# A change to a kernel

A Trainium2 kernel in raw Bass. Each change is traced through the code before it is run; then its result is given, and at the end why.

## The inputs

From the reference program:

~~~python
D_MODEL = 1024
BATCH = 1
SEQ = 512
DEPTH = 2
N_MIXERS = 3
POOL_WINDOWS = (2, 4, 8, 16)
POOL_GROUPS = len(POOL_WINDOWS)
POOL_GROUP_DIM = D_MODEL // POOL_GROUPS
SGU_CHUNK = 128
SGU_WIDTH = D_MODEL
SGU_HEAD_DIM = 128
SGU_HEADS = SGU_WIDTH // SGU_HEAD_DIM
MLA_HEADS = 16
MLA_Q_LORA = 256
MLA_KV_LORA = 128
MLA_NOPE = 128
MLA_ROPE = 64
MLA_V = 128
ROPE_THETA = 10000.0
Q_BLOCK = 128
D_FF = 4 * D_MODEL
RMS_EPS = 1e-6
LN_EPS = 1e-5
MAX_POS_OFFSET = 4096
N_POOL_LAYERS = len(range(0, DEPTH, N_MIXERS))
N_SGU_LAYERS = len(range(1, DEPTH, N_MIXERS))
N_MLA_LAYERS = len(range(2, DEPTH, N_MIXERS))
DEPTH_2 = 1
HEAD_DIM = 64
D_ATTN = D_MODEL // 2
D_RWKV = D_MODEL - D_ATTN
N_Q_HEADS = D_ATTN // HEAD_DIM
N_KV_HEADS = max(1, N_Q_HEADS // 4)
Q_PER_KV = N_Q_HEADS // N_KV_HEADS
D_KV = N_KV_HEADS * HEAD_DIM
WINDOW = 128
BLOCK = 128
N_BUCKETS = 32
MAX_DISTANCE = 128
N_RWKV_HEADS = D_RWKV // HEAD_DIM
LORA_DECAY = 64
LORA_ICLR = 64
LORA_GATE = 128
def setup_inputs(seed=0):
    out = dict(first_inputs(seed))
    for name, value in second_inputs(seed + 1).items():
        if name != "x":
            out[name + "_2"] = value
    return out
def setup_inputs(seed=0):
    import zlib
    import numpy as np
    out = dict(_drawn_inputs(seed))
    spreads = {}
    factors = {'sgu_ln_g': 2.818,
     'sgu_ln_b': 8.0,
     'norm_mix_post_2': 3.461,
     'norm_ffn_pre_2': 3.413,
     'norm_ffn_post_2': 4.987,
     'sinks_2': 8.0,
     'ln_x_g_2': 4.145,
     'ln_x_b_2': 4.465,
     'conv_b_2': 3.446}
    for name, (base, spread) in spreads.items():
        noise = np.random.default_rng([zlib.crc32(name.encode()), seed]).standard_normal(out[name].shape)
        drawn = base * np.exp(spread * noise) if base else spread * noise
        out[name] = __import__('jax').numpy.asarray(drawn.astype(out[name].dtype))
    for name, factor in factors.items():
        out[name] = (out[name] * factor).astype(out[name].dtype)
    return out
~~~

## The kernel

This version passes the check below. Parts that the changes do not touch are left out, as marked.

~~~python
import math
from contextlib import ExitStack
import numpy as np
import concourse.bass as bass
from concourse import mybir
F32 = mybir.dt.float32
FR = mybir.dt.float32r
ACT = mybir.ActivationFunctionType
ALU = mybir.AluOpType
AX = mybir.AxisListType.X
P = 128
D = 1024
# ... lines 13 to 57 left out
    at = np.arange(P + 16)[None, :]
# ... lines 59 to 74 left out
SLABS = {"mlp0": 0, "sgu_in": 41, "sgu_out": 49, "mlp1": 53, "proj": 94, "w_out": 104, "ffn": 108}
N_SLABS = 168
GROUPS = {"mlp0": 0, "sgu_in": 10, "sgu_out": 14, "mlp1": 16, "proj": 26, "w_out": 31, "ffn": 33}
# ... lines 78 to 114 left out
    earlier = [r for r in range(s) if raw_slot(r) == raw_slot(s)]
# ... lines 116 to 123 left out
    return sum(count for (q, j), count in ADA1_UNITS.items() if stage_slab("mlp0", q, j) <= s)
# ... lines 125 to 135 left out
    count = {"act": 0, "dve": 0}
# ... lines 137 to 165 left out
WIDE_EMPTIED = [(WIDE_EMPTIER[name], sum(WIDE_EMPTIER[n] == WIDE_EMPTIER[name] for n, _ in WIDE[:x + 1]))
                for x, (name, _) in enumerate(WIDE)]
ADA_ORDER = (2, 0, 3, 1, 4, 5, 6, 8, 7, 9, 10, 11)
ADA_SLOT = (0, 1, 2, 3, 0, 2, 1, 3, 0, 2, 1, 3)
ADA1_LOADS = 24
ADA_SUMMED = (4,) * 4 + (1,) * 6 + (8,) * 2
ADA_STEPS = [m + (1 < m < 8) for m in ADA_SUMMED]
# ... lines 173 to 185 stand in the diff
MILESTONE = {name: n + 1 for names in MILESTONES.values() for n, name in enumerate(names)}
MILESTONE_OF = {name: engine for engine, names in MILESTONES.items() for name in names}
class Sems:
    def __init__(self, nc):
        self.nc, self.handles = nc, {}
    def __call__(self, name):
        if name in MILESTONE_OF:
            name = f"{MILESTONE_OF[name]}_milestone"
# ... lines 194 to 199 stand in the diff
    def on(self, ins):
        ins.then_inc(self.sem, 1)
        self.n += 1
        return self.n
class Quartered:
    def __init__(self, place, tmp, stage, between=None, raw_more=None):
# ... lines 206 to 228 left out
class Places:
    def __init__(self, nc):
        def keep(name, shape, dt=F32):
            return nc.alloc_sbuf_tensor(name, shape, dt)
        self.xT = keep("xT", [P, DT, T])
# ... lines 234 to 237 left out
        self.gain = keep("gain", [P, 48])
        self.rstd_diag = keep("rstd_diag", [P, 4, P])
        self.rstd_rows = keep("rstd_rows", [P, 4])
        self.scale_rows = keep("scale_rows", [P, 2, 4])
        self.tmp = keep("tmp", [P, 2, T])
        self.sink = keep("sink", [P, 8])
        self.c_act = keep("c_act", [P, DT])
        self.mean_ones = keep("mean_ones", [P, P])
        self.ones = keep("ones", [P, P])
        self.eps = keep("eps", [P, 3])
# ... lines 248 to 250 left out
        self.bank = nc.alloc_psum_tensor("bank", [P, 8, 512], F32)
        def stage(to, side=None):
# ... lines 253 to 263 left out
        ring = rings(0)
# ... lines 265 to 284 left out
        self.h_hi = place("h_hi", [P, DT, T], FR)
        self.h_lo = place("h_lo", [P, DT, T], FR)
# ... lines 287 to 296 left out
        self.sq_c = place("sq_c", [P, 4, T])
# ... lines 298 to 302 left out
        self.g_hi = place("g_hi", [P, DT, T], FR)
        self.g_lo = place("g_lo", [P, DT, T], FR)
# ... lines 305 to 316 left out
        self.scale = place("scale", [P, T])
# ... lines 318 to 339 left out
        self.bias = place_brief("bias", [P, 8, 256])
# ... lines 341 to 357 left out
        self.rows = place_s("rows", [P, 2, 3, 2, 2, 64])
# ... lines 359 to 377 left out
        w_hi = place("w_hi1", [P, 2, 4, 512], FR)
# ... lines 379 to 387 left out
        ring = rings(2)
# ... lines 389 to 393 left out
        self.conv = place("conv", [P, 2, T])
        s.close()
# ... lines 396 to 401 stand in the diff
        self.x_rows2 = self.xT[:, :, :].rearrange("p (n k) t -> p n (k t)", n=4)
        self.post_g, self.pre_g = (self.bT[:, 2 * q:2 * q + 2].rearrange("p i t -> p (i t)") for q in range(2))
        self.first_rstd = self.rstd_diag[:, :, :].rearrange("p j t -> p (j t)")
    def ring(self, s):
        hi, lo = self.rings[0 if s < SLABS["w_out"] else 1 if s < SLABS["ffn"] else 2]
        slot = s % 2 if s < SLABS["w_out"] else (s - SLABS["w_out"]) % 2
        return hi[slot], lo[slot]
# ... lines 409 to 422 left out
    def modv(self, layer, part, k):
        a = 54 * layer + 8 * part + k
        return self.mod[:, a:a + 1]
LAST_APART = (NORM_MIX1, NORM_MLP1)
LAST_ORDER = ((0, 0), (0, 1), (0, 2), (0, 3), (1, 2), (1, 3), (1, 0), (1, 1))
def additions(norm):
    return 6 if norm in LAST_APART else 7
def added(norm, k):
    return "dve_added", sum(additions(n) for n in ADDED_ON_DVE[:ADDED_ON_DVE.index(norm)]) + k
# ... lines 432 to 516 left out
        slot, place, before = raw_slot(s), m.raw_place(s), raw_before(s)
        if s in (4, 5):
            sy.wait_ge(sem("normed_lo"), 8)
            sy.wait_ge(sem("x_moved"), 16)
        elif slot >= 2 and s == SLABS["mlp1"] + slot:
            sy.wait_ge(sem("slab_used"), SLABS["mlp1"])
# ... lines 523 to 525 left out
            sy.wait_ge(sem("hi_made"), before + 1)
            sy.wait_ge(sem("lo_made"), before + 1)
# ... lines 528 to 547 left out
            sy.wait_ge(sem("hi_made"), stage_slab("mlp0", 3, 0))
            sy.wait_ge(sem("lo_made"), stage_slab("mlp0", 3, 0))
# ... lines 550 to 558 left out
def tensor_program(te, t, m, sem):
    bank, ident, ones = m.bank, m.ident, m.ones
    halves = [slice(0, 64), slice(64, 128)]
    def in_halves(out, stationary, moving, start, stop):
        for rr in halves:
            mm = te.matmul(out[rr], stationary[:, rr], moving, start=start, stop=stop, skip_group_check=True)
        return mm
    def emptied(group, n):
        engine, count = EMPTIED[group][n]
        te.wait_ge(sem(f"{engine}_emptied"), count)
    def slab(s, group, hi, lo, first, last, before_k=None, before_n=None, weights_stationary=True, k_outer=False, after_n=None, before_tile=None, after_k=None, b=0):
        w_hi, w_lo = m.ring(s)
        te.wait_ge(sem("hi_made"), s + 1)
        te.wait_ge(sem("lo_made"), s + 1)
        order = [(n, k) for k in range(4) for n in range(4)] if k_outer else [(n, k) for n in range(4) for k in range(4)]
        for n, k in order:
# ... lines 575 to 581 left out
            if weights_stationary:
                three = ((w_hi[:, k, tile], hi[:, k]), (w_hi[:, k, tile], lo[:, k]),
                         (w_lo[:, k, tile], hi[:, k]))
            else:
                three = ((hi[:, k, tile], w_hi[:, k]), (hi[:, k, tile], w_lo[:, k]),
# ... lines 587 to 593 stand in the diff
                after_n(n)
            if after_k and n == 3 and k < 3:
                after_k(k)
        mm.then_inc(sem("slab_used"), 1)
    def product(stage, q, name, block, b, before, start=True):
        s = product_slab(stage, q, name)
        st, slot = m.quartered[stage], BLOCK_SLOT[block.partition("_")[0]]
        w_hi, w_lo = m.ring(s)
        te.wait_ge(sem("hi_made"), s + 1)
        te.wait_ge(sem("lo_made"), s + 1)
        te.wait_ge(sem("block_hi"), block_count(stage, q, block))
        te.wait_ge(sem("block_lo"), block_count(stage, q, block))
        for n in range(2):
            before(n)
            tile = slice(P * n, P * n + P)
            for k in range(4):
                hi, lo = st.hi[:, slot, k, tile], st.lo[:, slot, k, tile]
                for j, (x, w) in enumerate(((hi, w_hi), (hi, w_lo), (lo, w_hi))):
                    mm = te.matmul(bank[:, b + n], x, w[:, k], start=start and k == 0 and j == 0, stop=k == 3 and j == 2,
                                   skip_group_check=True)
            if n == 0 and (stage, q, name) == ("ffn", 3, "a22"):
                mm.then_inc(sem("tile_full"), 1)
        mm.then_inc(sem("slab_used"), 1)
    def products(stage, q, last_group):
        def updated(q, name):
            def before(n):
# ... lines 620 to 633 left out
    def keep_busy(s, times, b=6):
        w_hi = m.ring(s)[0]
        te.wait_ge(sem("hi_made"), s + 1)
        for _ in range(times):
            te.matmul(bank[:, b], w_hi[:, 0, 0:P], w_hi[:, 0], start=True, stop=True)
    def norm_mean(norm, squares):
        name, count = added(norm, additions(norm))
        te.wait_ge(sem(name), count)
        apart = norm in LAST_APART
        for j in range(4):
            mm = in_halves(bank[:, 4, j:j + 1], squares[:, 3, P * j:P * j + P], m.mean_ones[:, 0:1], j == 0, not apart)
        if apart:
            te.wait_ge(sem("squared"), 8 * norm + 8)
            for j in range(4):
                mm = in_halves(bank[:, 4, j:j + 1], squares[:, 0, P * j:P * j + P], m.mean_ones[:, 0:1], False, True)
        mm.then_inc(sem("meaned"), 1)
    def norm_spread(norm):
        te.wait_ge(sem("diag_made"), norm + 1)
# ... lines 652 to 659 stand in the diff
        mm = te.transpose(bank[:, 7, P * j:P * j + P], m.vec_rows[:, j], ident)
    mm.then_inc(sem("vec_turned"), 1)
    te.wait_ge(sem("bands_in"), 16)
    te.wait_ge(sem("set_up"), MILESTONE["set_up"])
    te.matmul(bank[:, 4, 0:64].rearrange("p (g t) -> p g t", g=4), ones[:, :], m.bands[:, 0, :, 0:16],
              start=True, stop=True).then_inc(sem("band_summed"), 1)
# ... lines 666 to 678 left out
    def ada_rows(i):
        slot = ADA_SLOT[i]
        if i == 0:
            te.wait_ge(sem("silu_made"), MILESTONE["silu_made"])
# ... lines 683 to 686 left out
        for k in range(first, 8):
            strip = slice(32 * (k % 4), 32 * (k % 4) + 32)
            mm = te.matmul(bank[strip, 6 + i % 2], m.c_wide[:, k], m.ada_ring[:, slot, k], start=k < first + 4, stop=k >= 4,
                           skip_group_check=True)
# ... lines 691 to 741 left out
    te.wait_ge(sem("rel_masked"), MILESTONE["rel_masked"])
    te.wait_ge(sem("band_sums_copied"), MILESTONE["band_sums_copied"])
    te.matmul(bank[0:8, 4, 0:384], m.rel[:, :], m.buckets[:, :], start=True, stop=True).then_inc(sem("looked_up"), 1)
# ... lines 745 to 753 left out
    te.wait_ge(sem("table_made"), MILESTONE["table_made"])
# ... lines 755 to 758 left out
    mm.then_inc(sem("meaned"), 1)
# ... lines 760 to 769 left out
    def mlp(layer, norm):
# ... lines 771 to 782 left out
        for q in range(4):
            for g in range(2):
                group, s = g0 + 2 * q + g, stage_slab(stage, q, 2 * g)
                starting = layer == 0 and q + g == 0
                for k in range(2):
                    def before_n(n):
# ... lines 789 to 794 left out
                    def before_k(kk):
                        normed(norm, 4 * k + kk)
                    def after_n(n):
                        if q == plain and g == 0:
                            for o in turned.get((k, n), ()):
                                rows_back(layer, o)
# ... lines 801 to 808 stand in the diff
            if q < plain:
                products(stage, q, g0 + 2 * q + 1)
        for g in range(2):
            group, s = g0 + 8 + g, stage_slab(stage, plain, 4 + 2 * g)
            for k in range(2):
                def before_n(n):
                    emptied(group - 1, n)
                def before_k(kk):
                    te.wait_ge(sem("u_hi_made"), 8 * layer + 4 * k + kk + 1)
                    te.wait_ge(sem("u_lo_made"), 8 * layer + 4 * k + kk + 1)
                def after_n(n):
# ... lines 820 to 843 left out
    def two_slabs(name, g, hi, lo, before_k=None, weights_stationary=True, k_outer=False, beside=None):
        group, s = GROUPS[name] + g, SLABS[name] + 2 * g
        for k in range(2):
            def before_n(n):
                emptied(group - 1, n)
            def wait_k(kk):
                before_k(4 * k + kk)
            def after_n(n):
                if beside:
                    beside(k, n)
            slab(s + k, group, hi[:, 4 * k:4 * k + 4], lo[:, 4 * k:4 * k + 4], k == 0, k == 1,
                 wait_k if before_k else None, before_n, weights_stationary, k_outer and k == 0, after_n)
            after_n(3)
# ... lines 857 to 863 stand in the diff
            for q in range(2):
                mm = te.matmul(bank[:, 6 + q], ones[0:1, :], m.bs_row[0:1, 512 * q:512 * q + 512], start=True, stop=True)
            mm.then_inc(sem("bs_spread"), 1)
        elif (k, n) == (1, 1):
            te.wait_ge(sem("ws_masked"), MILESTONE["ws_masked"])
            te.wait_ge(sem("bs_copied"), MILESTONE["bs_copied"])
            for q in range(2):
                mm = te.matmul(bank[:, 6 + q], ones[:, :], m.wsT[:, 4 * q:4 * q + 4].rearrange("p h t -> p (h t)"), start=True, stop=True)
            mm.then_inc(sem("ws_summed"), 1)
# ... lines 873 to 891 left out
    two_slabs("sgu_in", 2, m.h_hi, m.h_lo)
    two_slabs("sgu_in", 3, m.h_hi, m.h_lo, beside=first_heads)
    ada1_sum(ADA1_LOADS)
# ... lines 895 to 906 stand in the diff
        te.wait_ge(sem("second_added"), 7)
        for j in range(4):
            mm = in_halves(bank[:, 4, 4 + j:5 + j], m.first_rstd[:, P * j:P * j + P], m.mean_ones[:, 0:1], True, True)
        mm.then_inc(sem("second_meaned"), 1)
    def scale_spread():
        te.wait_ge(sem("scale_diag"), MILESTONE["scale_diag"])
        te.matmul(m.rstd_bank, ones[:, :], m.first_rstd, start=True, stop=True).then_inc(sem("scale_spread"), 1)
    def first_spread():
        te.wait_ge(sem("scale_copied"), MILESTONE["scale_copied"])
# ... lines 916 to 921 left out
        te.wait_ge(sem("first_copied"), MILESTONE["first_copied"])
        for i in range(4):
            mm = te.matmul(bank[:, 4 + i], m.lora[0:64, P * i:P * i + P], m.zT[0:64, 0], start=True, stop=True)
        mm.then_inc(sem("decay_full"), 1)
    def rates():
        te.wait_ge(sem("decay_copied"), MILESTONE["decay_copied"])
        for i in range(4):
            mm = te.matmul(bank[:, 4 + i], m.lora[64:128, P * i:P * i + P], m.zT[64:128, 0], start=True, stop=True)
        mm.then_inc(sem("rates_full"), 1)
    def key_norms():
        te.wait_ge(sem("keys_squared"), MILESTONE["keys_squared"])
        te.wait_ge(sem("rates_copied"), MILESTONE["rates_copied"])
# ... lines 934 to 939 left out
        te.wait_ge(sem("key_norms_spread"), MILESTONE["key_norms_spread"])
# ... lines 941 to 959 left out
        group, s = GROUPS["proj"] + place, SLABS["proj"] + 2 * place
# ... lines 961 to 1018 left out
        tok = slice(P * j, P * j + P)
# ... lines 1020 to 1026 left out
        tok = slice(P * j, P * j + P)
# ... lines 1028 to 1072 left out
        b, at = s_at[c]
# ... lines 1074 to 1109 left out
        b, at = s_at[c]
        te.wait_ge(sem("pt_made"), u + 1)
        before = 2 * u if c else 2 * (u - 2) + 1
# ... lines 1113 to 1206 left out
        group, s = GROUPS["w_out"] + g, SLABS["w_out"] + 2 * g
# ... lines 1208 to 1231 left out
        w_hi, w_lo = m.ring(s)
        te.wait_ge(sem("hi_made"), s + 1)
        te.wait_ge(sem("lo_made"), s + 1)
# ... lines 1235 to 1248 left out
        mm.then_inc(sem("slab_used"), 1)
# ... lines 1250 to 1268 left out
def scalar_program(se, t, m, sem):
    bank = m.bank
# ... lines 1271 to 1276 left out
    def split_to(until):
        for s in range(made["slabs"], min(until + 1, N_SLABS)):
            stage, q, product = product_of(s)
            if product in ("s1", "s3"):
                se.wait_ge(sem("raw_added"), 64 * quarter(stage, q) + (32 if product == "s1" else 64))
            elif product in SUMMED_HERE:
                se.wait_ge(sem("sum_made"), 2 * quarter(stage, q) + (1 if product == "s2" else 2))
            else:
                se.wait_ge(sem(f"raw_in{raw_slot(s)}"), 32 * raw_loads(s))
            if s >= 2:
                se.wait_ge(sem("slab_used"), s - 1)
            se.activation(m.ring(s)[0], m.raw_place(s), ACT.Copy).then_inc(sem("hi_made"), 1)
            made["slabs"] = s + 1
    def emptied(group, n):
        engine, count = EMPTIED[group][n]
        se.wait_ge(sem(f"{engine}_emptied"), count)
    def full(last_slab, group, n):
        if n < 3:
            se.wait_ge(sem("tile_full"), 3 * group + n + 1)
        else:
            se.wait_ge(sem("slab_used"), last_slab + 1)
    def square(norm, k, src, squares):
        if k >= 4:
            name, count = added(norm, k - 3)
            se.wait_ge(sem(name), count)
        place = squares[:, (k - 1) % 3] if k else squares[:, 3]
        se.activation(place, src, ACT.Square).then_inc(sem("squared"), 1)
    def root(norm):
        se.wait_ge(sem("meaned"), norm + 1)
# ... lines 1306 to 1312 stand in the diff
                ins = se.activation(hi[:, k], m.tmp[:, k % 2], ACT.Copy)
            ins.then_inc(sem("normed_hi"), 1)
    se.dma_start(m.bands[:, :, :, :].rearrange("p b g t -> p (b g t)"), t["bands"]).then_inc(sem("bands_in"), 16)
    se.wait_ge(sem("vec_ready"), MILESTONE["vec_ready"])
    se.activation(m.c_act[:, :], m.vec[:, VEC_AT["c"]:VEC_AT["c"] + 8], ACT.Silu)
    se.activation(m.c_wide[:, :, 0], m.vec[:, VEC_AT["c"]:VEC_AT["c"] + 8], ACT.Silu).then_inc(sem("silu_made"), 1)
    se.wait_ge(sem("set_up"), MILESTONE["set_up"])
# ... lines 1320 to 1324 left out
    se.activation(m.x_ms[:, :], m.x_ms[:, :], ACT.Sqrt, scale=1.0 / D, bias=m.eps[:, 0:1]).then_inc(sem("x_rooted"), 1)
# ... lines 1326 to 1328 left out
    se.wait_ge(sem("band_summed"), MILESTONE["band_summed"])
    se.activation(m.band_sums[:, :, :].rearrange("p g t -> p (g t)"), bank[:, 4, 0:64], ACT.Copy).then_inc(sem("band_sums_copied"), 1)
# ... lines 1331 to 1335 left out
            se.wait_ge(sem("looked_up"), MILESTONE["looked_up"])
            se.activation(m.table[:, :], bank[0:8, 4, 0:384], ACT.Copy).then_inc(sem("table_made"), 1)
# ... lines 1338 to 1348 left out
            se.wait_ge(sem("slab_used"), product_slab(stage, q, {"t3": "s1", "t4": "a11"}[name]) + 1)
        elif q:
            se.wait_ge(sem("slab_used"), product_slab(stage, q - 1, "a22") + 1)
# ... lines 1352 to 1365 left out
    def mlp(layer, norm, next_norm, h_shift):
        stage = f"mlp{layer}"
        s0, g0, st = SLABS[stage], GROUPS[stage], m.quartered[stage]
# ... lines 1369 to 1379 stand in the diff
                s, group = stage_slab(stage, q, 2 * g), g0 + 2 * q + g
                def relu(n):
                    full(s + 1, group, n)
# ... lines 1383 to 1385 left out
                def squared(n):
# ... lines 1387 to 1391 left out
                        se.wait_ge(sem("slab_used"), product_slab(stage, q - 1, "a22") + 1)
# ... lines 1393 to 1456 left out
        se.activation(m.pooled[:, k], m.xT[:, k], ACT.Square).then_inc(sem("squared"), 1)
# ... lines 1458 to 1467 left out
        s, group = SLABS["sgu_in"] + 2 * g, GROUPS["sgu_in"] + g
        split_to(s + 1)
        if g == 1:
            se.wait_ge(sem("bs_spread"), MILESTONE["bs_spread"])
# ... lines 1472 to 1485 left out
    for g in range(2):
        s = SLABS["sgu_out"] + 2 * g
        for k in range(2):
            split_to(s + k + 1)
            if g and k == 0:
# ... lines 1491 to 1499 stand in the diff
    root(NORM_FINAL)
    se.wait_ge(sem("second_mean_scaled"), MILESTONE["second_mean_scaled"])
    se.activation(m.scale_rows[:, 1], m.scale_rows[:, 1], ACT.Sqrt, bias=m.eps[:, 0:1]).then_inc(sem("second_rooted"), 1)
    split_to(SLABS["proj"] + 2)
    se.wait_ge(sem("scale_spread"), MILESTONE["scale_spread"])
# ... lines 1505 to 1517 left out
    def keys_squared():
# ... lines 1519 to 1535 left out
    def empty(place, tiles):
        s, group = SLABS["proj"] + 2 * place, GROUPS["proj"] + place
        for n in tiles:
# ... lines 1539 to 1541 left out
            if place == 0:
                emptied(GROUPS["proj"], n)
                se.activation(dest[o], m.bT[:, n], ACT.Copy, scale=m.one_less[:, o - 6:o - 5]).then_inc(sem("shift_started"), 1)
            elif o < 6:
                se.activation(dest[o], bank[:, b], ACT.Copy, scale=0.125 if o < 4 else 1.0).then_inc(sem("act_emptied"), 1)
            else:
# ... lines 1548 to 1554 stand in the diff
    first = SLABS["proj"]
    for n in range(4):
        normed_hi((n,))
# ... lines 1558 to 1787 left out
def vector_program(ve, t, m, sem):
# ... lines 1789 to 1796 left out
    def split_to(until):
        for s in range(made["slabs"], min(until + 1, N_SLABS)):
            ve.wait_ge(sem("hi_made"), s + 1)
            hi, lo = m.ring(s)
            ve.tensor_tensor(lo, m.raw_place(s), hi.bitcast(F32), ALU.subtract).then_inc(sem("lo_made"), 1)
            made["slabs"] = s + 1
    def full(last_slab, group, n):
        if n < 3:
            ve.wait_ge(sem("tile_full"), 3 * group + n + 1)
        else:
            ve.wait_ge(sem("slab_used"), last_slab + 1)
    def emptied(group, n):
        engine, count = EMPTIED[group][n]
        ve.wait_ge(sem(f"{engine}_emptied"), count)
    def inverse_and_diagonal(norm):
        ve.wait_ge(sem("rooted"), norm + 1)
        n = own.on(ve.reciprocal(m.rstd_rows[:, :], m.rstd_rows[:, :]))
        ve.wait_ge(own.sem, n)
        ve.tensor_tensor(m.rstd_diag[:, :, :], ident.unsqueeze(1).broadcast_to([P, 4, P]),
                         m.rstd_rows[:, :].unsqueeze(2).broadcast_to([P, 4, P]), ALU.mult).then_inc(sem("diag_made"), 1)
    def add_square(norm, k, squares):
        before = 8 * norm + k + 1
        ve.wait_ge(sem("squared"), before)
        if k > 1:
            name, count = added(norm, k - 1)
# ... lines 1822 to 1828 stand in the diff
                ve.wait_ge(sem("normed_hi"), at + k - 1)
                ve.wait_ge(sem("normed_lo"), at + k - 1)
            ve.scalar_tensor_tensor(out=m.tmp[:, k % 2], in0=src[:, k], scalar=gain(k), in1=m.rstd_bank,
                                    op0=ALU.mult, op1=ALU.mult).then_inc(sem("scaled"), 1)
        scale(ks[0])
        for k in ks:
            if k + 1 in ks:
                scale(k + 1)
            ve.wait_ge(sem("scaled"), at + k + 1)
            ve.wait_ge(sem("normed_hi"), at + k + 1)
            if shift:
                ins = ve.scalar_tensor_tensor(out=lo[:, k], in0=m.tmp[:, k % 2], scalar=shift(k), in1=hi[:, k].bitcast(F32),
                                              op0=ALU.add, op1=ALU.subtract)
            else:
                ins = ve.tensor_tensor(lo[:, k], m.tmp[:, k % 2], hi[:, k].bitcast(F32), ALU.subtract)
            ins.then_inc(sem("normed_lo"), 1)
# ... lines 1845 to 2039 left out
    def mlp(layer, norm, next_norm, first_norm):
# ... lines 2041 to 2095 left out
        for g in range(2):
# ... lines 2097 to 2108 left out
            for n in range(4):
# ... lines 2110 to 2115 left out
                elif g and n:
                    add_square(next_norm, o - 1, sq)
        if layer:
            for o in range(4, 8):
# ... lines 2120 to 2128 stand in the diff
                                op0=ALU.mult, op1=ALU.subtract).then_inc(sem("gained_lo"), 1)
    def add_second_square(o):
        ve.wait_ge(sem("second_squared"), o + 1)
# ... lines 2132 to 2222 left out
    for g in range(2):
        s, group = SLABS["sgu_out"] + 2 * g, GROUPS["sgu_out"] + g
        for k in range(2):
            split_to(s + k + 1)
# ... lines 2227 to 2239 stand in the diff
    ve.wait_ge(sem("rooted"), NORM_FINAL + 1)
    n = own.on(ve.reciprocal(first_rows, m.rstd_rows[:, :]))
# ... lines 2242 to 2256 left out
    at = VEC_AT["rwkv_shift_mix_2"]
    ve.tensor_scalar(m.one_less[:, 0:14], m.vec[:, at:at + 14], -1.0, 1.0, ALU.mult, ALU.add).then_inc(sem("mix_complement"), 1)
    at = VEC_AT["k_a_2"]
# ... lines 2260 to 2262 left out
    def shift(place, tiles):
        for n in tiles:
            o, b = PROJ_TILES[place][n], 4 * (place == 4) + n
            if o >= 6:
                shifted["n"] += 1
                ve.wait_ge(sem("shift_started"), shifted["n"])
                ve.scalar_tensor_tensor(out=dest[o][:, 1:], in0=bank[:, b, 0:T - 1], scalar=m.col("rwkv_shift_mix_2", o - 6),
                                        in1=dest[o][:, 1:], op0=ALU.mult, op1=ALU.add).then_inc(sem("dve_emptied"), 1)
# ... lines 2271 to 2313 left out
    def r_decayed():
        for i in range(4):
            ve.wait_ge(sem("dve_emptied"), EMPTIED[GROUPS["proj"] + 3][i][1])
            ins = ve.tensor_tensor(m.rT[:, i], m.rT[:, i], m.cum[:, i], ALU.mult)
        ins.then_inc(sem("r_decayed"), 1)
    def inverses(high, low):
# ... lines 2320 to 2322 left out
        for r in range(high, low - 1, -1):
# ... lines 2324 to 2329 left out
            ins = ve.tensor_tensor(m.y[:, 0:r, r:32], m.y[:, 0:r, r:32], part, ALU.subtract)
# ... lines 2331 to 2335 left out
    def scaled_out(n):
        full(first + 1, GROUPS["proj"], n)
        ve.tensor_tensor(m.bT[:, n], bank[:, n], m.scale[:, :], ALU.mult).then_inc(sem("dve_emptied"), 1)
    def first_shift(n):
        o = PROJ_TILES[0][n]
        ve.wait_ge(sem("shift_started"), n + 1)
# ... lines 2342 to 2348 stand in the diff
            ve.wait_ge(sem("normed_lo"), at_scaled + k - 1)
        ve.scalar_tensor_tensor(out=m.tmp[:, k % 2], in0=m.xT[:, k], scalar=m.gain[:, 40 + k:41 + k], in1=m.scale[:, :],
                                op0=ALU.mult, op1=ALU.mult).then_inc(sem("scaled"), 1)
    def normed_lo(k):
        ve.wait_ge(sem("scaled"), at_scaled + k + 1)
# ... lines 2354 to 2713 left out
def gpsimd_program(ge, t, m, sem):
# ... lines 2715 to 2757 left out
    for q in range(QUARTERS["mlp1"]):
        add("mlp1", q, "s1", 1, 1)
        add("mlp1", q, "s3", 1, 0)
# ... lines 2761 to 2768 stand in the diff
    for part in range(2):
        gg = slice(16 * part, 16 * part + 16)
# ... lines 2771 to 2779 left out
    def unit_scaled(u):
# ... lines 2781 to 2786 left out
        for q, src in enumerate((m.kkT, m.bT)):
            ins = ge.tensor_tensor(m.kend[:, q].rearrange("p i (c s) -> p i c s", c=2),
# ... lines 2789 to 2871 left out
~~~

## The check

Each version is built for the chip and then run in the instruction-level simulator with its race detector on. The run must end, and the outputs must be finite and agree with the reference within bounds. A version can fail by a data race, a semaphore race, a deadlock, NaN or inf, wrong values, a read of memory that it has not written, or a refusal by the build. The simulator fills memory that was never written with NaN and refuses most reads of bytes that still belong to an earlier tile. The race detector takes semaphore waits and drains, with what follows from them, as order. Queue order serves between TensorE's matmuls and transposes, except in the row-tile case below; on another engine it does not order a compute instruction's write after an earlier compute instruction's read, whatever the distance. It also counts as data races, when nothing orders them, two engines on one PSUM bank and 32-partition quadrant, reads included; two matmuls from different row tiles of one tiling mode into one bank and quadrant; and two Pool instructions in which different Q7 cores both read or both write the same 16 partitions, the cores being counted from each operand's start partition. A wait on an engine's compute instruction covers its earlier compute instructions. Most reads of SBUF or PSUM bytes last written under another tensor's name are refused, padding included.

## Change 1, to the kernel above

~~~diff
--- before.py
+++ after.py
@@ -173,13 +173,13 @@
 NORM_MLP0, NORM_MIX1, NORM_MLP1, NORM_FINAL = range(4)
 ADDED_ON_DVE = (NORM_MIX1, NORM_MLP1, NORM_FINAL)
 NORM_PROJ = "proj"
-NORMED = {NORM_MLP0: 0, NORM_MIX1: 1, NORM_MLP1: 2, NORM_PROJ: 3}
+NORM_AT = {NORM_MLP0: 0, NORM_MIX1: 8, NORM_MLP1: 16, NORM_PROJ: 28}
 MILESTONES = {
-    "pe": ("vec_turned", "band_summed", "looked_up", "ws_turned", "bs_spread", "ws_summed", "second_meaned", "scale_spread", "decay_full", "rates_full",
+    "pe": ("vec_turned", "band_summed", "looked_up", "ws_turned", "bs_spread", "ws_summed", "half_full0", "half_full1", "half_full2", "half_full3", "half_meaned", "half_spread", "second_meaned", "scale_spread", "decay_full", "rates_full",
             "key_norms_full", "key_norms_turned"),
-    "act": ("silu_made", "x_rooted", "band_sums_copied", "table_made", "bs_copied", "v_rooted", "second_rooted", "scale_copied", "first_copied", "decay_copied", "rates_copied", "keys_squared",
+    "act": ("silu_made", "x_rooted", "band_sums_copied", "table_made", "bs_copied", "v_rooted", "half_squared4", "half_squared5", "half_squared6", "half_squared7", "half_rooted", "half_copied", "rest_copied", "second_rooted", "scale_copied", "first_copied", "decay_copied", "rates_copied", "keys_squared",
             "key_norms_rooted"),
-    "dve": ("rel_masked", "set_up", "vec_ready", "mix_gain0", "mix_gain1", "pool_gain0", "pool_gain1", "low_gain", "high_gain", "ws_masked", "second_mean_scaled", "scale_diag", "keys_scaled", "key_norms_spread", "kk_normed",
+    "dve": ("rel_masked", "set_up", "vec_ready", "mix_gain0", "mix_gain1", "pool_gain0", "pool_gain1", "low_gain", "high_gain", "ws_masked", "half_mixed4", "half_mixed5", "half_added4", "half_mixed6", "half_added5", "half_mixed7", "half_added6", "half_diag", "second_mean_scaled", "scale_diag", "keys_scaled", "key_norms_spread", "kk_normed",
             "a_decayed", "k_scaled", "r_decayed", "inverted", "state_cleared", "post_half", "last_half"),
     "pool": ("y_zeroed", "y_cleared", "xt_cleared", "half_set"),
 }
@@ -194,6 +194,8 @@
         if name not in self.handles:
             self.handles[name] = self.nc.alloc_semaphore(name)
         return self.handles[name]
+def reached(engine, sem, name):
+    engine.wait_ge(sem(name), MILESTONE[name])
 class Tally:
     def __init__(self, sem):
         self.sem, self.n = sem, 0
@@ -396,6 +398,7 @@
         self.last_g = self.tmp[:, :, :].rearrange("p a t -> p (a t)")
         self.ident = self.cst("ident")
         self.rstd_bank = self.bank[:, 5]
+        self.rstd_copy = self.rstd_diag[:, :, :].rearrange("p j t -> p (j t)")
         self.rT = self.ar[:, :, 1]
         self.kk = self.ar[:, :, 0]
         self.x_before = [a[:, 2 * q:2 * q + 2].rearrange("p i t -> p (i t)") for a in (self.kkT, self.vvT) for q in range(2)]
@@ -587,7 +590,7 @@
                          (lo[:, k, tile], w_hi[:, k]))
             for j, (x, y) in enumerate(three):
                 mm = te.matmul(bank[:, b + n], x, y, start=first and k == 0 and j == 0, stop=last and k == 3 and j == 2,
-                               skip_group_check=s == SLABS["ffn"] + 1)
+                               skip_group_check=s in (SLABS["mlp1"] + 1, SLABS["ffn"] + 1))
             if last and k == 3 and n < 3:
                 mm.then_inc(sem("tile_full"), 1)
             if after_n and k == 3 and n < 3:
@@ -652,8 +655,9 @@
         te.matmul(m.rstd_bank, ones[:, :], m.rstd_diag[:, :, :].rearrange("p j t -> p (j t)"),
                   start=True, stop=True).then_inc(sem("spread"), 1)
     def normed(norm, k):
-        te.wait_ge(sem("normed_hi"), 8 * NORMED[norm] + k + 1)
-        te.wait_ge(sem("normed_lo"), 8 * NORMED[norm] + k + 1)
+        at = NORM_AT[norm] + (4 if norm == NORM_MLP1 else 0)
+        te.wait_ge(sem("normed_hi"), at + k + 1)
+        te.wait_ge(sem("normed_lo"), at + k + 1)
     te.wait_ge(sem("ident_in"), 16)
     te.wait_ge(sem("vec_in"), 16)
     for j in range(4):
@@ -801,8 +805,11 @@
                     def after_k(kk):
                         if k == 0:
                             (lambda: ada_rows(8), lambda: (ada_sums(8), ada_rows(9)), lambda: ada_sums(9))[kk]()
+                    if layer and q + g + k == 0:
+                        mlp1_by_halves()
+                        continue
                     slab(s + k, group, m.h_hi[:, 4 * k:4 * k + 4], m.h_lo[:, 4 * k:4 * k + 4], k == 0, k == 1,
-                         before_k if q + g == 0 else None, before_n, k_outer=starting, after_n=after_n,
+                         before_k if q + g == 0 else None, before_n, k_outer=starting or layer == 1 and q + g == 0, after_n=after_n,
                          after_k=after_k if starting else None)
                     after_n(3)
                     slab_done(s + k)
@@ -857,7 +864,7 @@
     def spatial_weights(k, n):
         if (k, n) == (0, 3):
             te.wait_ge(sem("ws_in"), 32)
-            te.wait_ge(sem("scaled"), 8 * NORMED[NORM_MIX1] + 8)
+            te.wait_ge(sem("scaled"), NORM_AT[NORM_MIX1] + 8)
             for hh in range(DT):
                 mm = te.transpose(bank[:, 4 + hh // 4, P * (hh % 4):P * (hh % 4) + P], m.ws[:, hh], ident)
             mm.then_inc(sem("ws_turned"), 1)
@@ -895,12 +902,90 @@
     mix_head(4)
     mix_head(5)
     two_slabs("sgu_out", 0, m.g_hi, m.g_lo, gated, beside=last_heads)
-    two_slabs("sgu_out", 1, m.g_hi, m.g_lo)
-    keep_busy(SLABS["mlp1"], 8)
-    norm_mean(NORM_MLP1, m.sq_c)
-    keep_busy(SLABS["mlp1"], 6)
-    norm_spread(NORM_MLP1)
-    keep_busy(SLABS["mlp1"], 14)
+    def half_mean(h):
+        tokens = range(2 * h, 2 * h + 2)
+        to = bank[:, 4 if h else 0]
+        if h:
+            name, count = added(NORM_MLP1, additions(NORM_MLP1))
+            te.wait_ge(sem(name), count)
+        else:
+            reached(te, sem, "half_added6")
+        for j in tokens:
+            in_halves(to[:, j:j + 1], m.sq_c[:, 3, P * j:P * j + P], m.mean_ones[:, 0:1], j == 2 * h, False)
+        if h:
+            te.wait_ge(sem("squared"), 8 * NORM_MLP1 + 8)
+        else:
+            reached(te, sem, "half_squared7")
+        for j in tokens:
+            mm = in_halves(to[:, j:j + 1], m.sq_c[:, 0, P * j:P * j + P], m.mean_ones[:, 0:1], False, True)
+        mm.then_inc(sem("meaned" if h else "half_meaned"), 1)
+    def half_spread(h):
+        if h:
+            te.wait_ge(sem("diag_made"), NORM_MLP1 + 1)
+            to = bank[:, 5, 256:512]
+        else:
+            reached(te, sem, "half_diag")
+            to = bank[:, 1, 0:256]
+        te.matmul(to, ones[:, :], m.rstd_diag[:, 2 * h:2 * h + 2].rearrange("p j t -> p (j t)"),
+                  start=True, stop=True).then_inc(sem("spread" if h else "half_spread"), 1)
+    def sgu_out_by_halves():
+        group, s = GROUPS["sgu_out"] + 1, SLABS["sgu_out"] + 2
+        w_hi, w_lo = m.ring(s)
+        te.wait_ge(sem("hi_made"), s + 1)
+        te.wait_ge(sem("lo_made"), s + 1)
+        for h in range(2):
+            tok = slice(256 * h, 256 * h + 256)
+            for n in range(4):
+                tile = slice(P * n, P * n + P)
+                for k in range(4):
+                    for j, (a, b) in enumerate(((w_hi, m.g_hi), (w_hi, m.g_lo), (w_lo, m.g_hi))):
+                        mm = te.matmul(bank[:, 4 + n, tok], a[:, k, tile], b[:, k, tok], start=h == 0 and k == 0 and j == 0, stop=False,
+                                       skip_group_check=True)
+        mm.then_inc(sem("slab_used"), 1)
+        w_hi, w_lo = m.ring(s + 1)
+        te.wait_ge(sem("hi_made"), s + 2)
+        te.wait_ge(sem("lo_made"), s + 2)
+        for h in range(2):
+            tok = slice(256 * h, 256 * h + 256)
+            for n in range(4):
+                tile = slice(P * n, P * n + P)
+                if h:
+                    reached(te, sem, f"half_mixed{4 + n}")
+                for k in range(4):
+                    for j, (a, b) in enumerate(((w_hi, m.g_hi), (w_hi, m.g_lo), (w_lo, m.g_hi))):
+                        mm = te.matmul(bank[:, 4 + n, tok], a[:, k, tile], b[:, 4 + k, tok], start=False, stop=k == 3 and j == 2,
+                                       skip_group_check=True)
+                    if k == 3 and h == 0:
+                        mm.then_inc(sem(f"half_full{n}"), 1)
+                    elif k == 3 and n < 3:
+                        mm.then_inc(sem("tile_full"), 1)
+                    if (h, n, k) == (1, 0, 3):
+                        half_mean(0)
+                    elif (h, n, k) == (1, 2, 1):
+                        half_spread(0)
+        mm.then_inc(sem("slab_used"), 1)
+    def mlp1_by_halves():
+        s, at = SLABS["mlp1"], NORM_AT[NORM_MLP1]
+        w_hi, w_lo = m.ring(s)
+        te.wait_ge(sem("hi_made"), s + 1)
+        te.wait_ge(sem("lo_made"), s + 1)
+        reached(te, sem, "half_copied")
+        for h in range(2):
+            tok = slice(256 * h, 256 * h + 256)
+            for k in range(4):
+                te.wait_ge(sem("normed_hi"), at + 4 * h + k + 1)
+                te.wait_ge(sem("normed_lo"), at + 4 * h + k + 1)
+                for n in range(4):
+                    tile = slice(P * n, P * n + P)
+                    for j, (a, b) in enumerate(((w_hi, m.h_hi), (w_hi, m.h_lo), (w_lo, m.h_hi))):
+                        mm = te.matmul(bank[:, n, tok], a[:, k, tile], b[:, k, tok], start=h == 0 and k == 0 and j == 0, stop=False,
+                                       skip_group_check=True)
+                if (h, k) == (0, 0):
+                    half_mean(1)
+                elif (h, k) == (0, 1):
+                    half_spread(1)
+        mm.then_inc(sem("slab_used"), 1)
+    sgu_out_by_halves()
     mlp(1, NORM_MLP1)
     def two_means():
         norm_mean(NORM_FINAL, m.quartered["mlp1"].squares)
@@ -1306,7 +1391,7 @@
         se.activation(m.rstd_rows[:, :], bank[:, 4, 0:4], ACT.Sqrt, bias=m.eps[:, 0:1]).then_inc(sem("rooted"), 1)
     def normalise_hi(norm, hi, shift=None, ks=range(DT)):
         for k in ks:
-            se.wait_ge(sem("scaled"), 8 * NORMED[norm] + k + 1)
+            se.wait_ge(sem("scaled"), NORM_AT[norm] + k + 1)
             if shift:
                 ins = se.activation(hi[:, k], m.tmp[:, k % 2], ACT.Identity, bias=shift(k))
             else:
@@ -1369,11 +1454,13 @@
         sq, plain = st.squares, QUARTERS[stage]
         if layer == 0:
             split_to(0)
-        root(norm)
-        normalise_hi(norm, m.h_hi, h_shift, range(4))
         if layer == 0:
+            root(norm)
+            normalise_hi(norm, m.h_hi, h_shift, range(4))
             split_to(1)
-        normalise_hi(norm, m.h_hi, h_shift, range(4, 8))
+            normalise_hi(norm, m.h_hi, h_shift, range(4, 8))
+        else:
+            second_norm(norm, h_shift)
         split_to(s0 + 1)
         for q in range(4):
             for g in range(2):
@@ -1491,9 +1578,57 @@
                 for o in range(4):
                     emptied(GROUPS["sgu_out"], o)
                     square(NORM_MLP1, o, m.xT[:, o], m.sq_c)
-    for o in range(4, 8):
-        emptied(GROUPS["sgu_out"] + 1, o - 4)
-        square(NORM_MLP1, o, m.xT[:, o], m.sq_c)
+    def second_norm(norm, shift):
+        at, tokens = NORM_AT[norm], (slice(0, 256), slice(256, 512))
+        def half_square(h, k):
+            if h:
+                emptied(GROUPS["sgu_out"] + 1, k - 4)
+            else:
+                reached(se, sem, f"half_mixed{k}")
+            if h == 0 and k == 7:
+                reached(se, sem, "half_added4")
+            else:
+                name, count = added(norm, k - 3)
+                se.wait_ge(sem(name), count)
+            se.activation(m.sq_c[:, (k - 1) % 3, tokens[h]], m.xT[:, k, tokens[h]], ACT.Square).then_inc(
+                sem("squared" if h else f"half_squared{k}"), 1)
+        def half_root(h):
+            if h:
+                se.wait_ge(sem("meaned"), norm + 1)
+            else:
+                reached(se, sem, "half_meaned")
+            se.activation(m.rstd_rows[:, 2 * h:2 * h + 2], bank[:, 4 if h else 0, 2 * h:2 * h + 2], ACT.Sqrt,
+                          bias=m.eps[:, 0:1]).then_inc(sem("rooted" if h else "half_rooted"), 1)
+        def half_copy(h):
+            if h:
+                se.wait_ge(sem("spread"), norm + 1)
+            else:
+                reached(se, sem, "half_spread")
+            se.activation(m.rstd_copy[:, tokens[h]], bank[:, 5 if h else 1, tokens[h]], ACT.Copy).then_inc(
+                sem("rest_copied" if h else "half_copied"), 1)
+        def half_hi(h, k):
+            se.wait_ge(sem("scaled"), at + 4 * h + k + 1)
+            se.activation(m.h_hi[:, k, tokens[h]], m.tmp[:, k % 2, tokens[h]], ACT.Identity, bias=shift(k)).then_inc(sem("normed_hi"), 1)
+        for k in range(4, 8):
+            half_square(0, k)
+        half_root(0)
+        half_square(1, 4)
+        half_square(1, 5)
+        half_copy(0)
+        half_hi(0, 0)
+        half_square(1, 6)
+        half_hi(0, 1)
+        half_square(1, 7)
+        half_root(1)
+        half_hi(0, 2)
+        half_hi(0, 3)
+        half_copy(1)
+        for k in range(4):
+            half_hi(1, k)
+        split_to(SLABS["mlp1"] + 1)
+        for k in range(4, 8):
+            se.wait_ge(sem("scaled"), at + 4 + k + 1)
+            se.activation(m.h_hi[:, k], m.tmp[:, k % 2], ACT.Identity, bias=shift(k)).then_inc(sem("normed_hi"), 1)
     mlp(1, NORM_MLP1, NORM_FINAL, lambda k: m.modv(1, 3, k))
     split_to(SLABS["proj"] + 1)
     se.wait_ge(sem("second_meaned"), MILESTONE["second_meaned"])
@@ -1548,7 +1683,7 @@
                 se.activation(dest[o], bank[:, b], ACT.Copy, scale=m.one_less[:, o - 6:o - 5]).then_inc(sem("shift_started"), 1)
     def normed_hi(ks):
         for k in ks:
-            se.wait_ge(sem("scaled"), 8 * NORMED[NORM_PROJ] + k + 1)
+            se.wait_ge(sem("scaled"), NORM_AT[NORM_PROJ] + k + 1)
             if k % 4 == 0:
                 se.wait_ge(sem("slab_used"), first + k // 4 + 1)
             se.activation(m.h_hi[:, k], m.tmp[:, k % 2], ACT.Copy).then_inc(sem("normed_hi"), 1)
@@ -1822,7 +1957,7 @@
             ve.wait_ge(sem(name), count)
         ve.tensor_tensor(squares[:, 3], squares[:, 3], squares[:, (k - 1) % 3], ALU.add).then_inc(sem("dve_added"), 1)
     def normalise_lo(norm, src, lo, hi, gain, shift=None, ks=range(DT)):
-        at = 8 * NORMED[norm]
+        at = NORM_AT[norm]
         ve.wait_ge(sem("spread"), norm + 1)
         def scale(k):
             if k >= 2:
@@ -2120,9 +2255,105 @@
                 add_square(next_norm, o, sq)
                 add_second_square(o)
     def second_norm():
+        norm, at, tokens = NORM_MLP1, NORM_AT[NORM_MLP1], (slice(0, 256), slice(256, 512))
+        def half_mixed(h, o):
+            if h:
+                full(SLABS["sgu_out"] + 3, GROUPS["sgu_out"] + 1, o - 4)
+            else:
+                reached(ve, sem, f"half_full{o - 4}")
+            ve.scalar_tensor_tensor(out=m.xT[:, o, tokens[h]], in0=bank[:, o, tokens[h]], scalar=m.modv(1, 2, o), in1=m.xT[:, o, tokens[h]],
+                                    op0=ALU.mult, op1=ALU.add).then_inc(sem("dve_emptied" if h else f"half_mixed{o}"), 1)
+        def half_added(h, k):
+            if h:
+                ve.wait_ge(sem("squared"), 8 * norm + k + 1)
+                name, count = added(norm, k - 1)
+                ve.wait_ge(sem(name), count)
+            else:
+                reached(ve, sem, f"half_squared{k}")
+                name, count = added(norm, 3)
+                ve.wait_ge(sem(name), count)
+                if k > 4:
+                    reached(ve, sem, f"half_added{k - 1}")
+            ve.tensor_tensor(m.sq_c[:, 3, tokens[h]], m.sq_c[:, 3, tokens[h]], m.sq_c[:, (k - 1) % 3, tokens[h]], ALU.add).then_inc(
+                sem("dve_added" if h else f"half_added{k}"), 1)
+        def half_inverse(h):
+            if h:
+                ve.wait_ge(sem("rooted"), norm + 1)
+            else:
+                reached(ve, sem, "half_rooted")
+            rows = m.rstd_rows[:, 2 * h:2 * h + 2]
+            n = own.on(ve.reciprocal(rows, rows))
+            ve.wait_ge(own.sem, n)
+            ve.tensor_tensor(m.rstd_diag[:, 2 * h:2 * h + 2], ident.unsqueeze(1).broadcast_to([P, 2, P]),
+                             rows.unsqueeze(2).broadcast_to([P, 2, P]), ALU.mult).then_inc(sem("diag_made" if h else "half_diag"), 1)
+        def half_scale(h, k):
+            if k >= 2:
+                ve.wait_ge(sem("normed_hi"), at + 4 * h + k - 1)
+                ve.wait_ge(sem("normed_lo"), at + 4 * h + k - 1)
+            if k:
+                reached(ve, sem, "rest_copied" if h else "half_copied")
+                by = m.rstd_copy[:, tokens[h]]
+            elif h:
+                ve.wait_ge(sem("spread"), norm + 1)
+                by = bank[:, 5, tokens[h]]
+            else:
+                reached(ve, sem, "half_spread")
+                by = bank[:, 1, tokens[h]]
+            ve.scalar_tensor_tensor(out=m.tmp[:, k % 2, tokens[h]], in0=m.xT[:, k, tokens[h]], scalar=m.gain[:, 24 + k:25 + k], in1=by,
+                                    op0=ALU.mult, op1=ALU.mult).then_inc(sem("scaled"), 1)
+        def half_lo(h, k):
+            ve.wait_ge(sem("scaled"), at + 4 * h + k + 1)
+            ve.wait_ge(sem("normed_hi"), at + 4 * h + k + 1)
+            ve.scalar_tensor_tensor(out=m.h_lo[:, k, tokens[h]], in0=m.tmp[:, k % 2, tokens[h]], scalar=m.modv(1, 3, k),
+                                    in1=m.h_hi[:, k, tokens[h]].bitcast(F32), op0=ALU.add, op1=ALU.subtract).then_inc(sem("normed_lo"), 1)
+        def scale(k):
+            before = at + (8 if k < 6 else 4 + k - 1)
+            ve.wait_ge(sem("normed_hi"), before)
+            ve.wait_ge(sem("normed_lo"), before)
+            ve.scalar_tensor_tensor(out=m.tmp[:, k % 2], in0=m.xT[:, k], scalar=m.gain[:, 24 + k:25 + k], in1=m.rstd_copy,
+                                    op0=ALU.mult, op1=ALU.mult).then_inc(sem("scaled"), 1)
         ve.wait_ge(sem("gain_made"), 2)
-        inverse_and_diagonal(NORM_MLP1)
-        normalise_lo(NORM_MLP1, m.xT, m.h_lo, m.h_hi, lambda k: m.gain[:, 24 + k:25 + k], lambda k: m.modv(1, 3, k))
+        half_mixed(0, 4)
+        half_mixed(0, 5)
+        half_added(0, 4)
+        half_mixed(0, 6)
+        half_added(0, 5)
+        half_mixed(0, 7)
+        half_added(0, 6)
+        half_mixed(1, 4)
+        half_inverse(0)
+        half_mixed(1, 5)
+        half_added(1, 4)
+        half_scale(0, 0)
+        half_mixed(1, 6)
+        half_scale(0, 1)
+        half_lo(0, 0)
+        half_added(1, 5)
+        half_mixed(1, 7)
+        half_lo(0, 1)
+        half_added(1, 6)
+        half_scale(0, 2)
+        half_inverse(1)
+        half_lo(0, 2)
+        half_scale(0, 3)
+        half_lo(0, 3)
+        half_scale(1, 0)
+        half_scale(1, 1)
+        half_lo(1, 0)
+        half_scale(1, 2)
+        half_lo(1, 1)
+        half_scale(1, 3)
+        half_lo(1, 2)
+        half_lo(1, 3)
+        split_to(SLABS["mlp1"] + 1)
+        scale(4)
+        for k in range(4, 8):
+            if k < 7:
+                scale(k + 1)
+            ve.wait_ge(sem("scaled"), at + 4 + k + 1)
+            ve.wait_ge(sem("normed_hi"), at + 4 + k + 1)
+            ve.scalar_tensor_tensor(out=m.h_lo[:, k], in0=m.tmp[:, k % 2], scalar=m.modv(1, 3, k), in1=m.h_hi[:, k].bitcast(F32),
+                                    op0=ALU.add, op1=ALU.subtract).then_inc(sem("normed_lo"), 1)
     def gained_lo(o):
         ve.wait_ge(sem("gained_hi"), o + 1)
         ve.scalar_tensor_tensor(out=m.h_lo[:, o], in0=m.xT[:, o], scalar=m.gain[:, 40 + o:41 + o], in1=m.h_hi[:, o].bitcast(F32),
@@ -2227,13 +2458,10 @@
             if g and k == 0:
                 for o in range(1, 4):
                     add_square(NORM_MLP1, o, m.sq_c)
-        for n in range(4):
-            o = 4 * g + n
+        for n in range(4 if g == 0 else 0):
             full(s + 1, group, n)
-            ve.scalar_tensor_tensor(out=m.xT[:, o], in0=bank[:, n], scalar=m.modv(1, 2, o), in1=m.xT[:, o],
+            ve.scalar_tensor_tensor(out=m.xT[:, n], in0=bank[:, n], scalar=m.modv(1, 2, n), in1=m.xT[:, n],
                                     op0=ALU.mult, op1=ALU.add).then_inc(sem("dve_emptied"), 1)
-            if g and n:
-                add_square(NORM_MLP1, o - 1, m.sq_c)
     mlp(1, NORM_MLP1, NORM_FINAL, second_norm)
     split_to(SLABS["proj"] + 1)
     first_rows, rows = m.scale_rows[:, 0], m.scale_rows[:, 1]
@@ -2342,7 +2570,7 @@
         shifted["n"] += 1
         ve.scalar_tensor_tensor(out=dest[o][:, 1:], in0=m.bT[:, n, 0:T - 1], scalar=m.col("rwkv_shift_mix_2", o - 6),
                                 in1=dest[o][:, 1:], op0=ALU.mult, op1=ALU.add).then_inc(sem("first_shifted"), 1)
-    at_scaled = 8 * NORMED[NORM_PROJ]
+    at_scaled = NORM_AT[NORM_PROJ]
     def normed_scaled(k):
         if k >= 2:
             ve.wait_ge(sem("normed_hi"), at_scaled + k - 1)
@@ -2761,8 +2989,8 @@
     ge.wait_ge(sem("slab_used"), SLABS["proj"])
     ge.dma_start(m.lora[0:64, :], t["w_decay_up_2"]).then_inc(sem("lora_in"), 16)
     ge.dma_start(m.lora[64:128, :], t["w_iclr_up_2"]).then_inc(sem("lora_in"), 16)
-    ge.wait_ge(sem("normed_lo"), 8 * NORMED[NORM_PROJ] + 8)
-    ge.wait_ge(sem("normed_hi"), 8 * NORMED[NORM_PROJ] + 8)
+    ge.wait_ge(sem("normed_lo"), NORM_AT[NORM_PROJ] + 8)
+    ge.wait_ge(sem("normed_hi"), NORM_AT[NORM_PROJ] + 8)
     ge.dma_start(m.tmp[:, 1], t["w_gate_up_2"]).then_inc(sem("gate_in"), 16)
     ge.wait_ge(sem("exps_made"), 2)
     ge.tensor_copy(m.pc[:, :, :], m.cum[:, :, :].rearrange("p i (c s) -> p i c s", s=64)[:, :, :, 63]).then_inc(sem("decayed"), 1)
~~~

### Trace

1. Hunks in order.
- `NORMED` becomes `NORM_AT` (0, 8, 16, 28). Milestone lists grow on pe, act and dve.
- `reached` is added.
- `rstd_copy` is a new view of `rstd_diag`.
- The `skip_group_check` condition now also covers slab 54.
- PE `normed` adds 4 for MLP1. PE `mlp` replaces slab 53 by `mlp1_by_halves`. The ws wait uses `NORM_AT`.
- PE: the second sgu_out group moves to banks 4-7 in 256-token halves. Half mean 0 goes to bank 0, half spread 0 to bank 1, mean 1 to bank 4, spread 1 to bank 5. The `keep_busy` calls go.
- ACT: a `second_norm` of half squares, roots, copies and `h_hi`. Squares 4-7 leave the old loop.
- DVE: a `second_norm` of half updates of `xT`, additions, inverses, scales and `h_lo`. The old g=1 updates go.
- The projection and Pool waits use `NORM_AT`.

2. Counts. MLP1 now makes 8 half results plus 4 full ones for `scaled`, `normed_hi` and `normed_lo`. 16+12 = 28, the new PROJ base. Full k=4 on PE waits for 16+4+4+1 = 25, the first full result after 24. `dve_added` gets adds 1-3 from `add_square` and 4-6 from `half_added(1, ·)`, six as `additions` says. `squared` gets four from `half_square(1, ·)`. `tile_full` gets three for the group, `slab_used` one each for 51, 52 and 53. All agree.

3. Milestone order.
- PE issues half_full0-3, then half_meaned at (1,0,3), then half_spread at (1,2,1), as listed.
- ACT issues half_squared4-7, half_rooted, half_copied, rest_copied, as listed.
- DVE issues mixed4, mixed5, added4, mixed6, added5, mixed7, added6, diag, as listed.
The counts mean the events named.

4. Are banks 4-7 free when slab 51 starts? Group 0's second slab waits `gated` for heads 4-7. The bodies of `gated`, `mix_head` and `last_heads` are left out, so which banks they use is not settled here. The printed lines show no fault.

5. Accumulation bits. In bank 4+n only h=0, k=0, j=0 has `start`; it clears the bits of the whole 2 KiB bank, as the Trainium skill's PSUM page says, so columns 256-511 are overwritten by the first h=1 matmul and then summed. Slab 52 adds to both halves with start=False. In `mlp1_by_halves` the same pattern holds in banks 0-3, and slab 54 follows with first=False. Half mean 0 starts bank 0 at j=0 in each row half; column 1 then overwrites and the `squares[:, 0]` pass adds. The values come out right.

6. Does PE write bank 4+n while DVE reads its first half? Slab 52 with h=1 calls `reached(te, sem, f"half_mixed{4 + n}")` before writing, after the DVE read of tokens 0-255. For h=1, DVE waits `tile_full` 3·group+n+1 or slab_used 53, after PE's last write to that bank. Closed by those waits.

7. Half mean 0 writes bank 0, last read by the DVE update of group 0. PE waits half_added6, a later DVE instruction, so the read is covered. Half spread 0 writes bank 1 later still, behind half_diag. Half mean 1 in bank 4 waits for `added(norm, 6)`, which follows `half_mixed(1, 7)`; spread 1 in bank 5 waits `diag_made`. PE against readers is ordered.

8. Square slots. Square k goes to slot (k-1)%3. First half: 4 to slot 0 after add 1, 5 to slot 1 after add 2, 6 to slot 2 after add 3, 7 to slot 0 after half_added4. Second half: 7 waits add 4, which is `half_added(1, 4)`. Both means read slot 3 and slot 0. No overwrite gets ahead of a read.

9. Is there a cycle? DVE `half_inverse(0)` needs half_rooted, which needs half_meaned, which needs half_added6 and half_squared7; all are earlier on their queues. PE's half_spread needs half_diag, issued before `half_mixed(1, 5)`, which needs only PE tile n=1. `half_inverse(1)` needs `meaned`, issued after (0,0) of slab 53, which needs normed_hi and normed_lo 17 and half_copied. `half_lo(0, 0)` stands earlier on DVE. Spread 1 needs 18, from `half_lo(0, 1)`, also earlier than `half_inverse(1)`. The hi split of slab 53 needs slab_used 52, which slab 51 supplies without waiting for the halves. No cycle is found.

10. Who reads bank 1 after half_spread? ACT, in `half_copy(0)`: `reached(se, sem, "half_spread")`, then an activation of `bank[:, 5 if h else 1, tokens[h]]`. DVE, in `half_scale(0, 0)`: `reached(ve, sem, "half_spread")` with `by = bank[:, 1, tokens[h]]`. Both read bank 1, columns 0-255, on all 128 partitions. Could another wait order them? Before the copy, ACT has waited in `half_square(1, 5)` for `half_mixed(1, 5)` and add 2, which precede `half_scale(0, 0)` on DVE. Before the scale, DVE has waited in `half_added(1, 4)` for the `half_square(1, 4)` result, which precedes the copy on ACT. The wait on half_copied stands under `if k:` and is skipped at k=0. The wait on `scaled` stands in `half_hi(0, 0)`, after the copy. Neither read is ordered with the other.

11. Does read against read count? The check says two engines on one bank and 32-partition quadrant, reads included. The skill's PSUM page also measures ScalarE read against VectorE read on one bank and quadrant as `PSUM_COLLISION`, mostly with wrong data. Both reads are released by the same increment, so an overlap is likely as well as unordered.

12. The same again for h=1: `half_copy(1)` and `half_scale(1, 0)` both wait only `spread` for norm+1 and read bank 5, columns 256-511. DVE's last ACT wait is normed_hi from `half_hi(0, 3)`, which stands before `half_copy(1)`. This pair is unordered too.

13. Remaining places. `rstd_copy` overlays `rstd_diag`: copy 0 writes tokens 0-255 after PE's spread has read them, `half_inverse(1)` writes the other half, and copy 1 follows spread 1. Bank 1 is rewritten by slab 53 only after half_copied and normed_lo 17, which follows the DVE scale. `tmp` reuse at k≥2 waits for both earlier readers; full `scale(4)` and `scale(5)` wait for 24. Each of these closes.

14. Weighing: counts, sums and progress hold. The unordered ACT and DVE reads of bank 1, and then of bank 5, exist on every schedule. The forecast is a data race by PSUM bank conflict, first on bank 1.

Verdict before the run: it fails with a data race (chance of passing: 6 in 100).

### Result

The version failed with a data race.

~~~text
PsumBankConflict: PSUM bank conflict (core 0): Activation READ(bank) and the earlier DVE READ(bank) both use PSUM bank 1, partitions 0-31, and nothing orders them: the earlier instruction is DVE instruction #549 and engine Activation is only synchronized with DVE instructions through #547.
Prior Instruction I-12905 : DVE TensorScalarPtr wait:S[pe_milestone]>=12 out=[dt.float32@tmp_set:[[1024, 128], [1, 256]]] in=[dt.float32@xT_set:[[4096, 128], [1, 256]], dt.float32@gain_set+24:[[48, 128], [1, 1]], dt.float32@bank_set+512:[[4096, 128], [1, 256]]] op0=AluOpType.mult reverse0=False op1=AluOpType.mult reverse1=False apply_transpose=False is_tensor_scalar_addr=False is_scalar_tensor_tensor=True is_tensor_tensor_scan=False negate_second_output=False  update:S[scaled]++1
Current Instruction I-10197 : ACT Activation wait:S[pe_milestone]>=12 out=[dt.float32@rstd_diag_set:[[512, 128], [1, 256]]] in=[dt.float32@bank_set+512:[[4096, 128], [1, 256]], 0, 1, 0] func=ActivationFunctionType.Copy  update:S[act_milestone]++1
~~~

## Trying a fix

Steps 10 to 12 found this fault: after `pe_milestone` 12, the half spread, DVE #549 is `half_scale(0, 0)` and the current Activation is `half_copy(0)`, ordered only through #547. A repair must order both halves; taking k=0 from `rstd_copy` like the other k does so.

~~~diff
--- before.py
+++ after.py
@@ -2291,13 +2291,6 @@
                 ve.wait_ge(sem("normed_hi"), at + 4 * h + k - 1)
                 ve.wait_ge(sem("normed_lo"), at + 4 * h + k - 1)
-            if k:
-                reached(ve, sem, "rest_copied" if h else "half_copied")
-                by = m.rstd_copy[:, tokens[h]]
-            elif h:
-                ve.wait_ge(sem("spread"), norm + 1)
-                by = bank[:, 5, tokens[h]]
-            else:
-                reached(ve, sem, "half_spread")
-                by = bank[:, 1, tokens[h]]
+            reached(ve, sem, "rest_copied" if h else "half_copied")
+            by = m.rstd_copy[:, tokens[h]]
             ve.scalar_tensor_tensor(out=m.tmp[:, k % 2, tokens[h]], in0=m.xT[:, k, tokens[h]], scalar=m.gain[:, 24 + k:25 + k], in1=by,
                                     op0=ALU.mult, op1=ALU.mult).then_inc(sem("scaled"), 1)
~~~

Only ACT now reads the spreads in banks 1 and 5; DVE reads the SBUF copy after its milestone. No cycle arises: `half_copy(0)` needs `half_mixed(1, 5)`, and `half_copy(1)` needs at most `half_scale(0, 3)` and `half_inverse(1)`, all earlier on DVE. PE already waits for `half_copied` before slab 53. No count changes. The remaining risk is a second fault hidden behind this one, likely in left-out code around banks 4 to 7. Chance of passing: 82 in 100.

The patched version passed the check.

The pass confirms that taking k=0 from `rstd_copy` removes the conflict in the simulator; the patched version was not run on a chip. This cures the fault: ACT is the one reader of each half spread, and the DVE read waits for the copy's completion. Given up are the direct PSUM read at k=0 and its independence from ACT's copy. The bank 5 half was mended in the same edit and not tested alone.

## Why change 1 failed

The rule, from the check and the message, counts two engines on one PSUM bank and 32-partition quadrant as a conflict where nothing orders them, reads included. A common producer increment orders each reader after PE and does not order the readers with each other.

Before the change `normalise_lo` on DVE read `m.rstd_bank`, and the printed lines had no ACT copy of the spread beside it.

The PSUM page of the Trainium skill measures ScalarE read with VectorE read on one bank and quadrant as `PSUM_COLLISION`, mostly with wrong data when they overlap. A chip would be harmed if the reads coincide, which their common release allows; not run there.

The trace in hindsight. The forecast was right. Step 10 decided it: it named the pair, showed both directions unordered and found the skipped wait under `if k:`. Step 11 supplied the read-against-read rule.

Step 12's second fault, on bank 5, was not reached by the failing run. By the code it is real, and the patched version removes it with the wait for `rest_copied` at every k. Step 4 rested on left-out lines. The patched version keeps that part, the counts and the accumulation order, so its pass supports steps 2 to 9 in the simulator.

To carry over. When a change lets a second engine access a PSUM bank and quadrant, even only to read and even at other columns, check that waits or drains, or what follows from them, order the two engines' accesses with each other. Waiting for the same producer increment does not, and ScalarE and VectorE reads of one bank and quadrant collide when they overlap in time.
